# A change to a kernel

A Trainium2 kernel in raw Bass. Each change is traced through the code before it is run; then its result is given, and at the end why.

## The inputs

From the reference program:

~~~python
D_MODEL = 1024
BATCH = 1
SEQ = 256
DEPTH = 1
N_MEM = 256
SB_HEADS = 8
SB_HEAD_DIM = 64
SB_WIDTH = SB_HEADS * SB_HEAD_DIM
ML_HEADS = 4
ML_HEAD_DIM = 128
ML_WIDTH = ML_HEADS * ML_HEAD_DIM
ML_CONV = 4
ML_CHUNK = 128
XA_HEADS = 4
XA_HEAD_DIM = 128
XA_WIDTH = XA_HEADS * XA_HEAD_DIM
N_BRANCH = 3
D_FF = 2816
FF_CONV = 3
Q_BLOCK = 128
EPS = 1e-6
IN_SIZES = (SB_WIDTH, SB_WIDTH, SB_WIDTH, ML_WIDTH, ML_WIDTH, ML_WIDTH, ML_WIDTH,
            ML_HEADS, ML_HEADS, XA_WIDTH, N_BRANCH * D_MODEL)
IN_TOTAL = sum(IN_SIZES)
DEPTH_2 = 2
MEM_LEN = 256
HG_HEADS = 8
HG_KDIM = 128
HG_VDIM = 128
HG_QK_W = HG_HEADS * HG_KDIM
HG_WIDTH = HG_HEADS * HG_VDIM
HG_CHUNK = 64
MLA_HEADS = 8
MLA_NOPE = 64
MLA_ROPE = 32
MLA_VDIM = 64
MLA_WIDTH = MLA_HEADS * MLA_VDIM
MLA_Q_RANK = 256
MLA_KV_RANK = 128
ROPE_THETA = 10000.0
MEM_HEADS = 4
MEM_HDIM = 128
MEM_WIDTH = MEM_HEADS * MEM_HDIM
MIX_WIDTH = HG_WIDTH + MLA_WIDTH + MEM_WIDTH
IN_WIDTH = sum(IN_SIZES_2)
RMS_EPS = 1e-6
def setup_inputs(seed=0):
    out = dict(first_inputs(seed))
    for name, value in second_inputs(seed + 1).items():
        if name != "x":
            out[name + "_2"] = value
    return out
def setup_inputs(seed=0):
    import zlib
    import numpy as np
    out = dict(_drawn_inputs(seed))
    spreads = {}
    factors = {'g_mix': 3.499,
     'ml_conv_b': 8.0,
     'ml_b_i': 64.0,
     'ml_g_out': 8.0,
     'g_mem': 8.0,
     'xa_g_q': 8.0,
     'xa_g_k': 8.0,
     'g_ffn': 3.784,
     'ff_conv_b': 7.596,
     'mem_2': 6.149,
     'hgrn_lb_logits_2': 4.042,
     'hgrn_out_norm_2': 8.0,
     'mla_q_norm_2': 8.0,
     'mla_kv_norm_2': 8.0,
     'w_mla_uq_2': 4.52,
     'w_mla_uk_2': 5.019,
     'w_mla_uv_2': 2.892,
     'w_mem_k_2': 6.875,
     'w_mem_v_2': 5.94}
    for name, (base, spread) in spreads.items():
        noise = np.random.default_rng([zlib.crc32(name.encode()), seed]).standard_normal(out[name].shape)
        drawn = base * np.exp(spread * noise) if base else spread * noise
        out[name] = __import__('jax').numpy.asarray(drawn.astype(out[name].dtype))
    for name, factor in factors.items():
        out[name] = (out[name] * factor).astype(out[name].dtype)
    return out
~~~

## The kernel

This version passes the check below. Parts that the changes do not touch are left out, as marked.

~~~python
import contextlib
import math
import numpy as np
import concourse.bass as bass
from concourse import mybir
F32 = mybir.dt.float32
F32R = mybir.dt.float32r
U32 = mybir.dt.uint32
I32 = mybir.dt.int32
ALU = mybir.AluOpType
ACT = mybir.ActivationFunctionType
AX = mybir.AxisListType
P = 128
SEQ, DM = 256, 1024
NB = SEQ // P
KT = DM // P
# ... lines 17 to 23 left out
FT = D_FF // P
HG_H, HG_D = 8, 128
# ... lines 26 to 28 left out
TRI = P + P + P
HALVES = (64, 32, 16, 8, 4, 2, 1)
SMALL = HALVES[2:]
def constants():
# ... lines 33 to 56 left out
    at, n = {}, 0
    for name, a in parts.items():
        at[name] = (n, n + a.shape[1])
# ... lines 60 to 69 left out
    return np.ascontiguousarray(table), at, np.ascontiguousarray(tree.reshape(P, -1))
# ... lines 71 to 75 left out
PARAM_NAMES = {"block1": ("g_mix", "g_mem", "g_ffn", "ml_conv_w", "ml_conv_b"), "ffn": ("ff_conv_w", "ff_conv_b"),
               "heads": ("xa_g_q", "xa_g_k", "hgrn_out_norm_2", "mla_q_norm_2", "mla_kv_norm_2"), "logits": ("hgrn_lb_logits_2",)}
PARAMS = {"block1": 0, "ffn": 8 * KT, "heads": 8 * KT + 8 * FT, "logits": 8 * KT + 8 * FT + 10,
# ... lines 79 to 96 left out
def block1_groups(a):
    w = a["w_in"][0]
    o = {}
    at = 0
    for name, n in (("sbq", 512), ("sbk", 512), ("sbv", 512), ("mlq", 512), ("mlk", 512), ("mlv", 512),
                    ("mlo", 512), ("if", 8), ("xaq", 512), ("gate", 3 * DM)):
        o[name] = at
        at += n
# ... lines 105 to 122 left out
def layer_groups(a, L):
    w = a["w_in_2"][L]
    o = {}
    at = 0
    for name, n in (("hgq", DM), ("hgf", DM), ("hgi", DM), ("hgg", DM), ("ckv", Q_RANK + KV_RANK + ROPE),
                    ("mlag", 512), ("memq", 512), ("memg", 512)):
        o[name] = at
        at += n
# ... lines 131 to 140 left out
    at = [name for name, _ in groups].index("hgg0")
    groups[at:] = [("mlaout0", mlaout[0]), ("hgo0", []), ("hgg0", hg["hgg0"]), ("hgo1", []), ("hgg1", hg["hgg1"]), ("hgo2", []),
                   ("mlaout1", mlaout[1])]
# ... lines 144 to 151 left out
class Signals:
    def __init__(self, new):
# ... lines 154 to 252 left out
        self.mla_yh = new("mla_yh")
        self.mla_yl = new("mla_yl")
        self.hg_l = new("hg_l")
        self.hg_n = new("hg_n")
        self.hg_x = new("hg_x")
        self.hg_u = new("hg_u")
        self.hg_v = new("hg_v")
        self.hg_f = new("hg_f")
        self.hg_lt = new("hg_lt")
        self.hg_lh = new("hg_lh")
        self.hg_ll = new("hg_ll")
        self.hg_d = new("hg_d")
        self.hg_e = new("hg_e")
        self.hg_z = new("hg_z")
# ... lines 267 to 272 stand in the diff
        self.hg_sc = new("hg_sc")
        self.hg_yl = new("hg_yl")
        self.hg_sq = new("hg_sq")
        self.hg_ss = new("hg_ss")
        self.hg_r = new("hg_r")
        self.hg_y = new("hg_y")
        self.hg_yh = new("hg_yh")
        self.ln_v = new("ln_v")
        self.ln_r = new("ln_r")
        self.ln_s = new("ln_s")
        self.eps_ok = new("eps_ok")
        self.merged = new("merged")
STAGES1, STAGES2 = 6, 5
TURN1 = {"h": (0, 0), "ml": (4, 8), "merged": (6, 12), "ffn": (10, 20), "end": (14, 28)}
TURN2 = {"x": (0, 0), "c": (4, 8), "end": (6, 11)}
UNITS = 8
def stack_kernel(nc, a, out):
    groups = [((None, name), ps) for name, ps in block1_groups(a)]
    for L in range(LAYERS):
# ... lines 292 to 295 left out
    for key, ps in groups:
# ... lines 297 to 299 left out
        elif key[1] == "memq":
            runs = [((key[0], name), b, b + 2) for b in (0, 2) for name in ("memq", "memg")]
        elif key[1] == "hgi1":
            runs = [(key, 0, 3), ((key[0], "mlaout0"), 0, 2), (key, 3, 4)]
        elif key[1] in ("hgout1", "memg", "mlaout0"):
# ... lines 305 to 315 left out
    with ctx:
# ... lines 317 to 323 left out
        y_hi = sb("y_hi", [P, FT, SEQ], F32R)
        y_lo = sb("y_lo", [P, FT, SEQ], F32R)
# ... lines 326 to 333 left out
        stat = sb("stat", [P, 256])
# ... lines 335 to 339 left out
        mix = ctx.enter_context(nc.psum_tensor("mix", [P, 4, 512], F32))
# ... lines 341 to 344 left out
        cols2 = par[:, PARAMS["ffn"]:PARAMS["heads"]].rearrange("p (v k) -> p v k", k=2 * FT)
        cols3 = par[:, PARAMS["heads"]:PARAMS["logits"]]
# ... lines 347 to 352 left out
        def ar(at, *dims):
            v = arena[:, at:at + math.prod(dims)]
# ... lines 355 to 371 left out
            def link(ins):
                count[0] += 1
                ins.then_inc(sem, 1)
                eng.wait_ge(sem, count[0])
# ... lines 376 to 381 left out
        def bank(name, L=None):
            return proj[place[L, name] % 2][:, :, :]
        def tiles(name, L=None):
            return bank(name, L).rearrange("p b (j t) -> p (b j) t", t=SEQ)
        def stage(n, L):
            return s.mixed, n if L is None else STAGES1 + STAGES2 * L + n
# ... lines 388 to 421 left out
        AT, AC = ar(0, HG_H, TRI), ar(3072, 16, 32)
        HZ = [ar(4096 + n * 2048, 4, 2, SEQ) for n in range(2)]
        HQT, HKT, HV, HGT = ar(14336, 8, SEQ), ar(10240, 8, SEQ), ar(12288, NB, DM), ar(8192, 8, SEQ)
        LNG, LNB = ar(12288, DM), ar(13312, DM)
        LF_hi = y_hi[:, 0:8, :].rearrange("p k t -> p (k t)").rearrange("p (b d) -> p b d", b=NB)
        LF_lo = y_lo[:, 0:8, :].rearrange("p k t -> p (k t)").rearrange("p (b d) -> p b d", b=NB)
        C_hi, C_lo = y_hi[:, 8:11, :], y_lo[:, 8:11, :]
        MEM_hi, MEM_lo = y_hi[:, 14:22, :], y_lo[:, 14:22, :]
        TREE_IN = ar(12288, 2048)
        def halves(mul, u, i):
            l = 4 * (u % 2) + i
            half = P if l == 0 else HALVES[l - 1]
            heads = slice(u // 2 * 2, u // 2 * 2 + 2)
            z = HZ[u % 2][:, i, :, :].rearrange("p h t -> p (h t)").rearrange("p (n s x) -> p n s x", s=2, x=half)
            k, q = HKT[:, heads, :], HQT[:, heads, :]
            kq = bass.AP(tensor=k.tensor, offset=k.offset, ap=[k.ap[0], [2 * half, SEQ // half], [q.offset - k.offset + half, 2], [1, half]])
            return mul(z, z, kq, ALU.mult)
        def pair_of(v, p):
            return v[:, 2 * p:2 * p + 2, :]
        def both(v, b_step, n):
            return bass.AP(tensor=v.tensor, offset=v.offset, ap=[v.ap[0], [TRI, 2], [b_step, 2], [1, n]])
        block = ctx.enter_context(nc.Block())
        @block.sync
        def _(sp):
            for c, loads in enumerate(pieces):
                if c in (0, 2):
                    half = slice(c * KT // 4, c * KT // 4 + KT // 2)
                    sp.dma_start(MEM[:, half, :], a["mem"][:, half, :]).then_inc(s.mem_rest if c else s.mem_in, 16)
# ... lines 450 to 459 left out
            for c in range(2):
                cols = slice(c * 512, (c + 1) * 512)
                sp.wait_ge(s.ln_x, 4 * LAYERS - 1 + c)
                sp.dma_start(out[0, P:SEQ, cols], X[:, 1, cols]).then_inc(s.out_done, 16)
            sp.wait_ge(s.out_done, 48)
        @block.gpsimd
        def _(pool):
            pool.wait_ge(s.w_lo, 4 * SLOTS)
            pool.dma_start(TREE_IN[:, :], a["tree"]).then_inc(s.tree_in, 16)
            pool.dma_start(gout[:, :], a["ml_g_out"].rearrange("l h d -> l (h d)").to_broadcast([P, 512])).then_inc(s.rows_in, 16)
            pool.dma_start(posi[:, :], a["positions"]).then_inc(s.rows_in, 16)
            mem2 = a["mem_2"]
            pool.wait_ge(s.ml_s, 1)
            pool.dma_start(MEM2_AT[None], mem2).then_inc(s.mem2_in, 16)
            for L in range(LAYERS):
                if L + 1 < LAYERS:
                    pool.wait_ge(*(stage(6, None) if L == 0 else stage(STAGES2, L - 1)))
# ... lines 477 to 483 stand in the diff
                pool.dma_start(LNB[:, :], a["ln_b_2"][L:L + 1, :].to_broadcast([P, DM])).then_inc(s.ln_in, 16)
# ... lines 485 to 491 stand in the diff
                    pe.wait_ge(evac[g % 2], g // 2)
                o_feature, o_token = tiles(name, L), bank(name, L)
                total = sum(piece_dims(loads)[0] for loads in ps)
                seen = sum(piece_dims(loads)[0] for loads in ps[:begin_at])
                k0 = tile0 + seen
                for n in range(begin_at, end_at):
                    loads = ps[n]
                    slot = at[n] % SPLIT
                    pe.wait_ge(s.w_lo, at[n] + 1)
                    k, cols = piece_dims(loads)
                    if ready is not None:
                        ready(seen + k)
                    wh = whi[slot][:, 0:k * cols].rearrange("p (k c) -> p k c", c=cols)
                    wl = wlo[slot][:, 0:k * cols].rearrange("p (k c) -> p k c", c=cols)
                    last = None
                    if name.rstrip("0123456789") in FEATURE_MAJOR:
                        rows = min(cols, P)
                        for j in range(cols // rows):
                            o = o_feature[0:rows, j, :]
                            for i in range(k):
                                begin, end = seen + i == 0, seen + i == total - 1
                                wc = slice(j * rows, (j + 1) * rows)
                                mm(o, wh[:, i, wc], hi[:, k0 + i, :], start=begin and j % 2 == 0, stop=False, skip_group_check=True)
                                mm(o, wh[:, i, wc], lo[:, k0 + i, :], start=False, stop=False, skip_group_check=True)
                                last = mm(o, wl[:, i, wc], hi[:, k0 + i, :], start=False, stop=end, skip_group_check=True)
                    else:
                        for b in range(NB):
                            o = o_token[:, b, 0:cols]
                            tb = slice(b * P, (b + 1) * P)
                            for i in range(k):
                                begin, end = seen + i == 0, seen + i == total - 1
                                mm(o, hi[:, k0 + i, tb], wh[:, i, :], start=begin, stop=False)
                                mm(o, hi[:, k0 + i, tb], wl[:, i, :], start=False, stop=False)
# ... lines 525 to 530 stand in the diff
            def project_by_block(name, L, hi, lo, begin_at, half):
                ps, at, o_token = shape[L, name], number[L, name], bank(name, L)
                for b in range(NB):
                    tb = slice(b * P, (b + 1) * P)
                    k0 = sum(piece_dims(loads)[0] for loads in ps[:begin_at])
                    for n in range(begin_at, len(ps)):
                        pe.wait_ge(s.w_lo, at[n] + 1)
                        k, cols = piece_dims(ps[n])
                        wh = whi[at[n] % SPLIT][:, 0:k * cols].rearrange("p (k c) -> p k c", c=cols)
                        wl = wlo[at[n] % SPLIT][:, 0:k * cols].rearrange("p (k c) -> p k c", c=cols)
                        o = o_token[:, b, 0:cols]
                        for i in range(k):
                            end = n == len(ps) - 1 and i == k - 1
                            mm(o, hi[:, k0 + i, tb], wh[:, i, :], start=False, stop=False)
                            mm(o, hi[:, k0 + i, tb], wl[:, i, :], start=False, stop=False)
                            last = mm(o, lo[:, k0 + i, tb], wh[:, i, :], start=False, stop=end)
                        if b == NB - 1:
                            last.then_inc(s.w_used, 1)
                        elif n == len(ps) - 1:
                            last.then_inc(half, 1)
                        k0 += k
            def turn(n, src, tile0=0):
                for k in range(tile0, tile0 + n):
                    for b in range(NB):
                        last = nc.tensor.transpose(mix[:, k // 2, (k % 2) * SEQ + b * P:(k % 2) * SEQ + (b + 1) * P], src(k, b), ident)
                    if k % 2 or k == tile0 + n - 1:
# ... lines 557 to 576 left out
            def values(V, W, heads):
                for hh, h in enumerate(heads):
# ... lines 579 to 582 left out
            project("xak", None, MEM_hi, MEM_lo, ready=lambda k: pe.wait_ge(s.mem_lo, k))
# ... lines 584 to 609 left out
            for grp, more in enumerate((("mlq", "mlk"), ("mlv", "mlo"))):
# ... lines 611 to 615 left out
                for hh in range(4):
                    h = 4 * grp + hh
                    rows = slice(64 * (h % 2), 64 * (h % 2) + 64)
# ... lines 619 to 661 left out
            project("out00", None, y_hi, y_lo, 4)
# ... lines 663 to 668 left out
            project("out01", None, y_hi, y_lo, 4)
# ... lines 670 to 683 left out
            for c in range(2):
                project(f"out2{c}", None, y_hi, y_lo, 0)
            for c in range(2):
                project(f"gate1{c}", None, act_hi, act_lo)
            for c in range(2):
                project(f"out1{c}", None, y_hi, y_lo, 8)
# ... lines 690 to 694 left out
            project("o0", None, act_hi, act_lo, ready=lambda k: pe.wait_ge(s.merged_lo, k))
# ... lines 696 to 700 left out
            project("up0", None, act_hi, act_lo, ready=lambda k: pe.wait_ge(s.ffn_lo, k))
            for c in range(1, FT // 2):
                project(f"up{c}", None, act_hi, act_lo)
            project("down0", None, y_hi, y_lo, ready=lambda k: pe.wait_ge(s.ff_l, (k + 1) // 2))
            project("down1", None, y_hi, y_lo, part=(0, 5))
            def layer(L):
# ... lines 707 to 709 left out
                if L == 0:
                    pe.wait_ge(*out_of("down0", None))
                    turn(KT // 2, lambda k, b: X[:, b, k * P:(k + 1) * P], 0)
                    project("down1", None, y_hi, y_lo, part=(5, 11), half=s.tok_half)
                    project("memq", L, act_hi, act_lo, ready=x_ready, part=(0, 2))
# ... lines 715 to 717 left out
                    project("memq", L, act_hi, act_lo, ready=x_ready, part=(2, 4))
                    project("memg", L, act_hi, act_lo, part=(2, 4))
                else:
# ... lines 721 to 723 left out
                    for part in ((0, 2), (2, 4)):
                        project("memq", L, act_hi, act_lo, ready=x_ready, part=part)
# ... lines 726 to 736 left out
                for c in range(2):
                    project(f"memout{c}", L, y_hi, y_lo)
# ... lines 739 to 786 left out
                def turn_logs(half):
                    for b in range(NB):
                        for j in range(4):
                            last = nc.tensor.transpose(mix[:, 2 + b, j * P:(j + 1) * P], HL[:, 4 * half + j, b * P:(b + 1) * P], ident)
# ... lines 791 to 793 left out
                def decays(u, begin, end):
                    pair, four = u // 2, u % 2
                    if u % 4 == 0 and begin == 0:
                        pe.wait_ge(s.hg_ll, 4 * L + (4 if u else 2))
                    for i in range(begin, end):
                        n, h, b = 4 * u + i, 2 * pair + i // 2, i % 2
                        if n >= 2:
                            pe.wait_ge(s.hg_e, 32 * L + n - 1)
                        o = mix[:, n % 2, :]
                        levels = tree[:, b, 4 * four:4 * four + 4, :].rearrange("p l t -> p (l t)")
                        mm(o, LF_hi[:, b, h * P:(h + 1) * P], levels, start=True, stop=False)
                        mm(o, LF_lo[:, b, h * P:(h + 1) * P], levels, start=False, stop=True).then_inc(s.hg_d, 1)
                pe.wait_ge(s.hg_f, L + 1)
                turn_logs(0)
                pe.wait_ge(s.mla_yl, L + 1)
                project("mlaout0", L, y_hi, y_lo, 8, part=(0, 1))
                pe.wait_ge(s.mla_g, 2 * L + 2)
                decays(0, 0, 2)
                turn_logs(1)
                pe.wait_ge(*stage(4, L))
# ... lines 814 to 849 stand in the diff
                    pe.wait_ge(s.hg_at, 4 * L + p + 1)
                    if p % 2 == 0:
                        pe.wait_ge(*out_of(f"hgi{p // 2}", L))
                    if p < 3:
                        g = place[L, f"hgo{p}"]
                        pe.wait_ge(evac[g % 2], g // 2)
                    for hd in range(2):
                        h = 2 * p + hd
                        o = pair_bank(p)[:, 0, hd * SEQ:(hd + 1) * SEQ]
                        mm(o, HV[:, 0, h * P:(h + 1) * P], AT[:, h, 0:SEQ], start=True, stop=False)
                        last = mm(o[:, P:SEQ], HV[:, 1, h * P:(h + 1) * P], AT[:, h, SEQ:TRI], start=False, stop=True)
                    last.then_inc(s.hg_o, 1)
                def squares(p):
                    pe.wait_ge(s.hg_sq, 4 * L + p + 1)
                    mm(pair_bank(p)[:, 1, :], ones, pair_of(HKT, p), start=True, stop=True).then_inc(s.hg_ss, 1)
                def y_ready(k):
# ... lines 866 to 871 stand in the diff
                        gates(4)
                    elif u < 7:
                        gates(u + 1)
                    else:
                        project("mlaout1", L, y_hi, y_lo, 8, part=(0, 1))
                    decays(u, 2, 4)
                    if u == 4:
# ... lines 879 to 894 stand in the diff
                squares(3)
                project("hgout0", L, y_hi, y_lo, ready=y_ready, part=(1, 3))
                project("hgout1", L, y_hi, y_lo, part=(0, 1))
                project("hgout0", L, y_hi, y_lo, ready=y_ready, part=(3, 4))
                if L + 1 < LAYERS:
                    project("hgout1", L, y_hi, y_lo, part=(1, 4), half=s.tok_half)
                else:
                    project_by_block("hgout1", L, y_hi, y_lo, 1, s.tok_half)
                if L + 1 < LAYERS:
                    pe.wait_ge(s.mem2_ok, L + 2)
                    project("memk", L, MEM_hi, MEM_lo)
            pe.wait_ge(s.tree_ok, 1)
            for L in range(LAYERS):
                layer(L)
        @block.scalar
        def _(act):
# ... lines 911 to 941 left out
            def turned(what, L, n, dst, scale, at=0):
                banks, _ = TURN1[what] if L is None else TURN2[what]
                if L is not None:
                    banks += TURN1["end"][0] + TURN2["end"][0] * L
                for k in range(at, at + n):
# ... lines 947 to 960 left out
            def attend_out(i, PB, y0, gated):
                for n in range(2):
# ... lines 963 to 968 left out
                    fn(y_hi[:, y0 + 2 * n:y0 + 2 * n + 2, :], src, ACT.Copy).then_inc(s.at_yh, 1)
# ... lines 970 to 1032 left out
            for grp in range(2):
# ... lines 1034 to 1052 left out
                fn(y_hi[:, 4 + 2 * grp:6 + 2 * grp, :], mix[:, 0, :].rearrange("p (j t) -> p j t", t=SEQ), ACT.Copy).then_inc(s.sb_yh, 1)
# ... lines 1054 to 1060 left out
            def gate(br, c, before=None):
                if before is not None:
# ... lines 1063 to 1078 left out
            turned("ml", None, 4, y_hi[:, 8:12, :], lambda k: 1.0)
# ... lines 1080 to 1103 left out
            def hidden_upper(c):
                act.wait_ge(s.ff_m, c + 1)
                fn(y_hi[:, 2 * c:2 * c + 2, :], FG[c % 2], ACT.Copy).then_inc(s.ff_h, 1)
# ... lines 1107 to 1123 left out
            def layer(L):
# ... lines 1125 to 1152 left out
                leave("hgq0", L, HQT[:, 0:4, :])
# ... lines 1154 to 1166 left out
                def below_one(half):
                    h = slice(4 * half, 4 * half + 4)
                    act.wait_ge(*out_of(f"hgf{half}", L))
                    link(fn(HT[:, h, :], HF[:, h, :], ACT.Abs))
                    return fn(HT[:, h, :], HT[:, h, :], ACT.Exp, scale=-1.0)
                def below_bound(half):
                    h = slice(4 * half, 4 * half + 4)
                    act.wait_ge(s.hg_u, 2 * L + half + 1)
                    return fn(HX[:, h, :], HX[:, h, :], ACT.Exp, scale=-1.0)
                def shares(grp):
                    act.wait_ge(s.mla_m, 2 * L + grp + 1)
                    for hh in range(4):
                        for b, cols in enumerate((slice(0, P), slice(P, TRI))):
# ... lines 1180 to 1185 left out
                def latent_out(grp):
                    act.wait_ge(s.mla_g, 2 * L + grp + 1)
                    fn(y_hi[:, 8 + 2 * grp:10 + 2 * grp, :], LY[grp], ACT.Copy).then_inc(s.mla_yh, 1)
# ... lines 1189 to 1206 left out
                leave("hgq1", L, HQT[:, 4:8, :])
# ... lines 1208 to 1214 left out
                def log_forget(half):
                    act.wait_ge(s.hg_lt, 2 * L + half + 1)
                    for b in range(NB):
                        fn(LF_hi[:, b, half * 512:half * 512 + 512], mix[:, 2 + b, :], ACT.Copy).then_inc(s.hg_lh, 1)
                def keys(b, e):
                    act.wait_ge(s.hg_n, L + 1)
                    for j in range(b, e):
                        fn(HKT[:, j, :], HKT[:, j, :], ACT.Exp, bias=cur[:, 12 + j:13 + j]).then_inc(s.hg_x, 1)
                def weights(u, b, e):
                    if u >= 2 and b == 0:
                        act.wait_ge(s.hg_pr, 8 * L + u - 1)
                    for i in range(b, e):
                        act.wait_ge(s.hg_d, 32 * L + 4 * u + i + 1)
                        fn(HZ[u % 2][:, :, i // 2, (i % 2) * P:(i % 2 + 1) * P], mix[:, i % 2, :].rearrange("p (l t) -> p l t", l=4), ACT.Exp).then_inc(s.hg_e, 1)
                def pair_bank(p):
                    return bank(f"hgo{p}", L) if p < 3 else mix[:, 0:2, :]
                def square(p):
                    act.wait_ge(s.hg_o, 4 * L + p + 1)
                    fn(pair_of(HKT, p), pair_bank(p)[:, 0, :].rearrange("p (h t) -> p h t", h=2), ACT.Square).then_inc(s.hg_sq, 1)
                def sums(p):
                    act.wait_ge(s.hg_ss, 4 * L + p + 1)
                    act.wait_ge(s.hg_w, 4 * L + p + 1)
                    fn(pair_of(HKT, p), pair_bank(p)[:, 1, :].rearrange("p (h t) -> p h t", h=2), ACT.Copy).then_inc(out_of(f"hgo{p}", L)[0], 1)
                def rounded(p):
                    act.wait_ge(s.hg_y, 4 * L + p + 1)
                    fn(pair_of(y_hi, p), pair_of(HQT, p), ACT.Copy).then_inc(s.hg_yh, 1)
# ... lines 1241 to 1253 left out
                for u in range(1, UNITS):
# ... lines 1255 to 1282 left out
                link(logs(HKT[:, 0:4, :], HKT[:, 0:4, :]))
                roots(HKT[:, 0:4, :]).then_inc(s.hg_r, 2)
                square(2)
                nc.scalar.preload_act_table(ACT.Ln)
                split_until(ahead_of("mlaout1", L, 0))
# ... lines 1288 to 1290 left out
                logs(pair_of(HKT, 2), pair_bank(2)[:, 1, :].rearrange("p (h t) -> p h t", h=2)).then_inc(out_of("hgo2", L)[0], 1)
# ... lines 1292 to 1294 left out
                roots(pair_of(HKT, 2)).then_inc(s.hg_r, 1)
                split_until(ahead_of("mlaout1", L, 1))
# ... lines 1297 to 1299 left out
                link(logs(pair_of(HKT, 3), pair_bank(3)[:, 1, :].rearrange("p (h t) -> p h t", h=2)))
                roots(pair_of(HKT, 3)).then_inc(s.hg_r, 1)
# ... lines 1302 to 1312 left out
        def _(dve):
            tt, ts, stt = nc.vector.tensor_tensor, nc.vector.tensor_scalar, nc.vector.scalar_tensor_tensor
            copy = nc.vector.tensor_copy
            split = [0]
            def split_until(n):
                while split[0] < n:
# ... lines 1319 to 1321 left out
                    tt(wlo[c % SPLIT][:, 0:w], raw[c % SLOTS][:, 0:w], f32(whi[c % SPLIT][:, 0:w]), ALU.subtract).then_inc(s.w_lo, 1)
# ... lines 1323 to 1328 left out
            def turned(what, L, n, hi, lo, scale, at=0, each=None):
                _, ntiles = TURN1[what] if L is None else TURN2[what]
                if L is not None:
                    ntiles += TURN1["end"][1] + TURN2["end"][1] * L
                for k in range(at, at + n):
                    if k % 2 == 0:
                        dve.wait_ge(s.tr_hi, ntiles + min(k + 2, at + n))
                    src = mix[:, k // 2, (k % 2) * SEQ:(k % 2 + 1) * SEQ]
                    if scale is None:
                        last = tt(lo[:, k, :], src, f32(hi[:, k, :]), ALU.subtract)
                    else:
                        last = stt(lo[:, k, :], src, scale(k), f32(hi[:, k, :]), ALU.mult, ALU.subtract)
                    if each is not None:
# ... lines 1342 to 1354 left out
            def attend_out(i, PB, y0, gate):
                for n in range(2):
                    hs = slice(2 * n, 2 * n + 2)
                    src = mix[:, n, :].rearrange("p (h t) -> p h t", h=2)
                    if gate is not None:
# ... lines 1360 to 1363 left out
                    y = slice(y0 + 2 * n, y0 + 2 * n + 2)
                    last = tt(y_lo[:, y, :], src, f32(y_hi[:, y, :]), ALU.subtract)
# ... lines 1366 to 1376 left out
            def mem_lower(tiles):
                for k in tiles:
                    if k % 2 == 0:
                        dve.wait_ge(s.mem_hi, k + 2)
                    stt(MEM_lo[:, k, :], MEM[:, k, :], cols1[:, 1, k:k + 1], f32(MEM_hi[:, k, :]), ALU.mult, ALU.subtract).then_inc(s.mem_lo, 1)
# ... lines 1382 to 1406 left out
            tt(LBX[:, 0:8], logits[:, 0, :], logits[:, 1, :], ALU.subtract)
            tt(LBX[:, 8:16], logits[:, 1, :], logits[:, 0, :], ALU.subtract).then_inc(s.lb_a, 1)
            nc.vector.memset(cur[:, 4:12], NEG)
            nc.vector.memset(cur[:, 12:20], 0.0)
            copy(cur[:, 0:1], cols3[:, 2:3])
            copy(cur[:, 1:3], cols3[:, 4:6])
            copy(cur[:, 3:4], cols3[:, 8:9])
            dve.wait_ge(s.rows_in, 32)
            posf, ang, k = stat[:, 128:130], stat[:, 130:162], stat[:, 162:194]
            link(copy(posf, posi[:, :]))
# ... lines 1417 to 1420 left out
            link(copy(turns[:, :], k))
            link(copy(k, turns[:, :]))
            for part in TURN_PARTS:
                link(stt(ang, k, -part, ang, ALU.mult, ALU.add))
# ... lines 1425 to 1433 left out
            link(stt(LBX, LBX, 0.0, LBL, ALU.max, ALU.add))
            ts(lb[:, :, :].rearrange("p v k -> p (v k)"), LBX, -1.0, None, ALU.mult)
            attend_out(0, XP, 0, None).then_inc(s.mixed, 1)
            def convolve(taps):
                for d in taps:
                    for j in range(8):
                        if d == 0:
                            last = ts(CV[:, j, :], PRE[:, j, :], cols1[:, 6, j:j + 1], cols1[:, 7, j:j + 1], ALU.mult, ALU.add)
                        else:
                            last = stt(CV[:, j, d:SEQ], PRE[:, j, 0:SEQ - d], cols1[:, 6 - d, j:j + 1], CV[:, j, d:SEQ], ALU.mult, ALU.add)
# ... lines 1444 to 1446 left out
            for grp, more in enumerate((("mlq", "mlk"), ("mlv", "mlo"))):
# ... lines 1448 to 1451 left out
                link(tt(SBB, SBB, SBA, ALU.subtract))
# ... lines 1453 to 1464 left out
                y = slice(4 + 2 * grp, 6 + 2 * grp)
                tt(y_lo[:, y, :], mix[:, 0, :].rearrange("p (j t) -> p j t", t=SEQ), f32(y_hi[:, y, :]), ALU.subtract)\
# ... lines 1467 to 1470 left out
            copy(ROWS[0][0:8, :], tiles("if")[0:8, 0, :]).then_inc(out_of("if", None)[0], 1)
# ... lines 1472 to 1479 left out
            link(stt(LF.rearrange("p (b h) -> p b h", b=NB), IF[:, :, 4:8], 0.0, l8, ALU.min, ALU.subtract))
# ... lines 1481 to 1484 left out
            tt(acol.rearrange("p (b h) -> p b h", b=NB), IF[:, :, 0:4], mix[:, 2, 0:8].rearrange("p (b h) -> p b h", b=NB), ALU.subtract)
# ... lines 1486 to 1488 left out
            for n in range(8):
                d = 1 << n
                copy(r4[dst][:, 0:d], r4[src][:, 0:d])
# ... lines 1492 to 1497 left out
            copy(emt, mix[:, 2, 16:24])
# ... lines 1499 to 1503 left out
            def branch(br, c):
                name, cols = f"out{br}{c}", slice(c * 512, (c + 1) * 512)
# ... lines 1506 to 1517 left out
            link(stt(MLW, mix[:, 0:4, 0:TRI], ML_D ** -0.5, MLD, ALU.mult, ALU.mult))
# ... lines 1519 to 1541 left out
            turned("ml", None, 4, y_hi[:, 8:12, :], y_lo[:, 8:12, :], None).then_inc(s.mixed, 1)
            split_until(pieces_until("gate21", None))
            dve.wait_ge(s.mem2_hi, 1)
            tt(MEM_lo, MEM2_AT[None], f32(MEM_hi), ALU.subtract).then_inc(s.mem2_ok, 1)
# ... lines 1546 to 1567 left out
            def hidden_lower(c):
                dve.wait_ge(s.ff_h, c + 1)
                y = slice(2 * c, 2 * c + 2)
                tt(y_lo[:, y, :], FG[c % 2], f32(y_hi[:, y, :]), ALU.subtract).then_inc(s.ff_l, 1)
            for c in range(FT // 2):
# ... lines 1573 to 1577 left out
                for d in (1, 2):
                    for j in range(4):
                        t = 2 * c + j % 2 + FT * (j // 2)
                        u = FU[c % 2][:, j, d:SEQ]
                        last = stt(u, tiles(name)[:, j, 0:SEQ - d], cols2[:, 2 - d, t:t + 1], u, ALU.mult, ALU.add)
# ... lines 1583 to 1590 left out
            def layer(L):
# ... lines 1592 to 1632 left out
                for b in range(NB):
# ... lines 1634 to 1640 left out
                    tt(t1, r[0], r[1], ALU.subtract)
# ... lines 1642 to 1650 left out
                    tt(k1, v[0], v[1], ALU.subtract)
                    link(tt(k2, v[2], v[3], ALU.add))
                    last = copy(LK[:, b, :, NOPE:QK_D], over(t, MLA_H))
                last.then_inc(s.mla_r, 1)
                if L + 1 < LAYERS:
                    dve.wait_ge(s.mem2_hi, L + 2)
                    tt(MEM_lo, MEM2_AT[L], f32(MEM_hi), ALU.subtract).then_inc(s.mem2_ok, 1)
                def bound_gap(half):
                    dve.wait_ge(*out_of(f"hgf{half}", L))
                    h = slice(4 * half, 4 * half + 4)
                    for j in range(4 * half, 4 * half + 4):
                        last = ts(HX[:, j, :], HF[:, j, :], cur[:, 4 + j:5 + j], None, ALU.subtract)
                    link(last)
                    stt(HX[:, h, :], HX[:, h, :], -1.0, HX[:, h, :], ALU.mult, ALU.max).then_inc(s.hg_u, 1)
# ... lines 1665 to 1667 left out
                def maxima(grp):
                    dve.wait_ge(s.mla_s, 2 * L + grp + 1)
                    link(stt(LS, mix[:, 0:4, 0:TRI], QK_D ** -0.5, over(cst("hide"), 4), ALU.mult, ALU.add))
# ... lines 1671 to 1682 left out
                def latent_lower(grp, signal):
                    dve.wait_ge(s.mla_yh, 2 * L + grp + 1)
                    y = slice(8 + 2 * grp, 10 + 2 * grp)
                    tt(y_lo[:, y, :], LY[grp], f32(y_hi[:, y, :]), ALU.subtract).then_inc(signal, 1)
                def logs_lower(half):
                    for b in range(NB):
                        dve.wait_ge(s.hg_lh, 4 * L + 2 * half + b + 1)
                        cols = slice(half * 512, half * 512 + 512)
                        tt(LF_lo[:, b, cols], mix[:, 2 + b, :], f32(LF_hi[:, b, cols]), ALU.subtract).then_inc(s.hg_ll, 1)
# ... lines 1692 to 1695 left out
                link(stt(HT, HF, 0.0, HT, ALU.min, ALU.subtract))
# ... lines 1697 to 1702 left out
                for j in range(HG_H):
                    last = ts(HL[:, j, :], HF[:, j, :], cur[:, 4 + j:5 + j], 0.0, ALU.subtract, ALU.min)
# ... lines 1705 to 1708 left out
                link(tt(HX, HX, HL, ALU.subtract))
                tt(HL, HT, HX, ALU.add).then_inc(s.hg_f, 1)
                split_until(ahead_of("hgi0", L, 2))
                latent_gated(1)
                split_until(ahead_of("hgi0", L, 3))
                logs_lower(0)
                latent_lower(1, s.mixed)
                split_until(ahead_of("hgi1", L, 0))
                dve.wait_ge(s.mla_pt, 2 * L + 2)
                tt(HKT, HT, HF, ALU.subtract).then_inc(s.hg_n, 1)
                logs_lower(1)
                dve.wait_ge(*done("mlaout0", L))
                tt(X[:, :, 0:512], bank("mlaout0", L), X[:, :, 0:512], ALU.add).then_inc(out_of("mlaout0", L)[0], 1)
                split_until(ahead_of("hgi1", L, 1))
                def factors(u):
                    dve.wait_ge(s.hg_e, 32 * L + 4 * u + 4)
# ... lines 1725 to 1732 stand in the diff
                        dve.wait_ge(s.hg_cp, 8 * L + u)
                    pair = u // 2
                    heads = slice(2 * pair, 2 * pair + 2)
                    ac = AC[:, 4 * pair:4 * pair + 4, :]
# ... lines 1737 to 1753 stand in the diff
                    dve.wait_ge(s.hg_cp, 8 * L + 2 * p + 2)
                    for j in range(4):
                        rows = slice(32 * j, 32 * j + 32)
                        last = copy(both(AT[rows, heads, 32 * j:32 * j + 32], SEQ, 32), AC[rows, 4 * p:4 * p + 4, :].rearrange("p (h b) t -> p h b t", b=2))
                    last.then_inc(s.hg_at, 1)
                def gated(p):
                    dve.wait_ge(s.hg_sq, 4 * L + p + 1)
                    o = bank(f"hgo{p}", L)[:, 0, :] if p < 3 else mix[:, 0, :]
                    tt(pair_of(HQT, p), o.rearrange("p (h t) -> p h t", h=2), pair_of(HGT, p), ALU.mult).then_inc(s.hg_w, 1)
                def scaled(p):
                    dve.wait_ge(s.hg_r, 4 * L + max(p + 1, 2))
                    dve.wait_ge(s.hg_w, 4 * L + p + 1)
                    stt(pair_of(HQT, p), pair_of(HQT, p), cur[:, 0:1], pair_of(HKT, p), ALU.mult, ALU.mult).then_inc(s.hg_y, 1)
                def lower(p):
                    dve.wait_ge(s.hg_yh, 4 * L + p + 1)
                    tt(pair_of(y_lo, p), pair_of(HQT, p), f32(pair_of(y_hi, p)), ALU.subtract).then_inc(s.hg_yl, 1)
                for u in range(UNITS):
                    if u == 5:
                        dve.wait_ge(*out_of("hgg0", L))
                        gated(0)
                    if u == 6:
                        gated(1)
                    factors(u)
# ... lines 1777 to 1783 stand in the diff
                    if u in (2, 4, 6):
                        diagonal(u // 2 - 1)
                    if u in (1, 2, 3):
                        split_until(ahead_of("hgg0", L, u - 1))
                    if u == 4:
                        split_until(ahead_of("hgg1", L, 0))
                    if u in (5, 6):
                        split_until(ahead_of("hgg1", L, u - 3))
                keep(UNITS - 1)
                dve.wait_ge(*out_of("hgg1", L))
                gated(2)
                scaled(0)
                diagonal(3)
                lower(0)
                split_until(ahead_of("mlaout1", L, 0))
                scaled(1)
                dve.wait_ge(*done("mlaout1", L))
                tt(X[:, :, 512:1024], bank("mlaout1", L), X[:, :, 512:1024], ALU.add).then_inc(out_of("mlaout1", L)[0], 1)
                lower(1)
                gated(3)
                scaled(2)
                split_until(ahead_of("mlaout1", L, 1))
                lower(2)
                split_until(ahead_of("hgout0", L, 0))
                scaled(3)
                lower(3)
                add_to_x("hgout0", L)
                def normed(b):
# ... lines 1812 to 1820 stand in the diff
                        stt(X[:, b, cols], X[:, b, cols], r, LNB[:, cols], ALU.mult, ALU.add).then_inc(s.ln_x, 1)
                st = stat[:, 128:152].rearrange("p (b c s) -> p b c s", b=NB, c=2)
                dve.wait_ge(*out_of("hgout0", L))
                for b in range(NB):
                    nc.vector.bn_stats(st[:, b, 0, :], X[:, b, 0:512])
                if L + 1 < LAYERS:
                    copy(cur[:, 0:1], cols3[:, 3:4])
                    copy(cur[:, 1:3], cols3[:, 6:8])
                    copy(cur[:, 3:4], cols3[:, 9:10])
                    copy(cur[:, 4:20], lb[:, :, :].rearrange("p v k -> p (v k)"))
                split_until(pieces_until("hgout1", L))
                for b in range(NB):
                    if b:
                        dve.wait_ge(*done("hgout1", L))
# ... lines 1835 to 1874 left out
~~~

## The check

Each version is built for the chip and then run in the instruction-level simulator with its race detector on. The run must end, and the outputs must be finite and agree with the reference within bounds. A version can fail by a data race, a semaphore race, a deadlock, NaN or inf, wrong values, a read of memory that it has not written, or a refusal by the build. The simulator fills memory that was never written with NaN and refuses most reads of bytes that still belong to an earlier tile.

## Change 1, to the kernel above

~~~diff
--- before.py
+++ after.py
@@ -267,6 +267,7 @@
         self.hg_zero = new("hg_zero")
         self.hg_pr = new("hg_pr")
         self.hg_cp = new("hg_cp")
+        self.hg_outer = new("hg_outer")
         self.hg_at = new("hg_at")
         self.hg_o = new("hg_o")
         self.hg_w = new("hg_w")
@@ -477,7 +478,7 @@
                     pool.dma_start(MEM2_AT[L], mem2).then_inc(s.mem2_in, 16)
                 pool.wait_ge(s.hg_lt, 2 * L + 2)
                 pool.wait_ge(s.hg_n, L + 1)
-                pool.wait_ge(s.hg_z, 8 * L + 1)
+                pool.wait_ge(s.hg_z, 32 * L + 4)
                 nc.gpsimd.memset(arena[:, 0:3584], 0.0).then_inc(s.hg_zero, 1)
                 pool.wait_ge(s.hg_o, 4 * L + 4)
                 pool.dma_start(LNG[:, :], a["ln_g_2"][L:L + 1, :].to_broadcast([P, DM])).then_inc(s.ln_in, 16)
@@ -485,7 +486,7 @@
         @block.tensor
         def _(pe):
             mm = nc.tensor.matmul
-            def project(name, L, hi, lo, tile0=0, ready=None, part=None, half=None):
+            def project(name, L, hi, lo, tile0=0, ready=None, part=None, half=None, amid=None):
                 g, ps, at = place[L, name], shape[L, name], number[L, name]
                 begin_at, end_at = part or (0, len(ps))
                 if g >= 2 and begin_at == 0:
@@ -525,6 +526,8 @@
                                 last = mm(o, lo[:, k0 + i, tb], wh[:, i, :], start=False, stop=end)
                             if half is not None and n == len(ps) - 1 and b == 0:
                                 last.then_inc(half, 1)
+                            if amid is not None and b == 0:
+                                amid()
                     last.then_inc(s.w_used, 1)
                     k0 += k
                     seen += k
@@ -814,36 +817,46 @@
                 project("mlaout0", L, y_hi, y_lo, 8, part=(1, 2))
                 decays(0, 2, 4)
                 project("hgi1", L, act_hi, act_lo, part=(3, 4))
-                def products(u):
-                    pair, four = u // 2, u % 2
-                    pe.wait_ge(s.hg_z, 8 * L + u + 1)
+                def inner(u, levels):
                     low = 0 if u == UNITS - 1 else 2
-                    if 0 < u < UNITS - 1:
-                        pe.wait_ge(s.hg_cp, 8 * L + u)
-                    elif u == 0:
-                        pe.wait_ge(s.hg_ll, 4 * L + 4)
-                    Z = HZ[u % 2]
                     for hd in range(2):
-                        h = 2 * pair + hd
-                        if four == 0:
-                            z = Z[:, 0, hd, :]
-                            last = mm(mix[:, 2, hd * P:(hd + 1) * P], z[:, 0:P], z[:, P:SEQ], start=True, stop=True)
-                            for b in range(NB):
-                                z = Z[:, 1, hd, b * P:(b + 1) * P]
-                                at = SEQ + (2 * hd + b) * 64
-                                mm(mix[0:64, 2, at:at + 64], z[:, 0:64], z[:, 64:P], start=True, stop=True)
-                                z, at = Z[:, 2, hd, b * P:(b + 1) * P], (2 * hd + b) * 32
-                                for n in range(2):
-                                    mm(mix[64 * n:64 * n + 32, 3, at:at + 32], z[:, 64 * n:64 * n + 32], z[:, 64 * n + 32:64 * n + 64], start=True, stop=True)
-                        for l in ((3,) if four == 0 else (4, 5, 6, 7, 8)):
-                            zk, zq = (Z[:, l % 4, hd, :],) * 2 if l < 8 else (HKT[:, h, :], HQT[:, h, :])
-                            at_bank, at = (3, P) if l == 3 else (low, (l - 4) * P) if l < 8 else (low + 1, 0)
+                        h = 2 * (u // 2) + hd
+                        for l in levels:
+                            zk, zq = (HZ[u % 2][:, l % 4, hd, :],) * 2 if l < 8 else (HKT[:, h, :], HQT[:, h, :])
+                            at_bank, at = (3, (l // 8 + 1) * P) if l in (3, 8) else (low, (l - 4) * P)
                             at += hd * 64
                             for b in range(NB):
                                 for j in range(4):
                                     t = slice(b * P + 32 * j, b * P + 32 * j + 32)
                                     last = mm(mix[32 * j:32 * j + 32, at_bank, at + 32 * b:at + 32 * b + 32], zk[:, t], zq[:, t], start=True, stop=True)
-                    last.then_inc(s.hg_pr, 1)
+                    return last
+                def outer_products(u):
+                    pe.wait_ge(s.hg_z, 32 * L + 4 * u + 4)
+                    if u:
+                        pe.wait_ge(s.hg_cp, 8 * L + u)
+                    else:
+                        pe.wait_ge(s.hg_ll, 4 * L + 4)
+                    inner(u, (8,))
+                    Z = HZ[0]
+                    for hd in range(2):
+                        z = Z[:, 0, hd, :]
+                        mm(mix[:, 2, hd * P:(hd + 1) * P], z[:, 0:P], z[:, P:SEQ], start=True, stop=True)
+                        for b in range(NB):
+                            z = Z[:, 1, hd, b * P:(b + 1) * P]
+                            at = SEQ + (2 * hd + b) * 64
+                            mm(mix[0:64, 2, at:at + 64], z[:, 0:64], z[:, 64:P], start=True, stop=True)
+                            z, at = Z[:, 2, hd, b * P:(b + 1) * P], (2 * hd + b) * 32
+                            for n in range(2):
+                                mm(mix[64 * n:64 * n + 32, 3, at:at + 32], z[:, 64 * n:64 * n + 32], z[:, 64 * n + 32:64 * n + 64], start=True, stop=True)
+                    inner(u, (3,)).then_inc(s.hg_pr, 1)
+                def early_products(u):
+                    pe.wait_ge(s.hg_z, 32 * L + 4 * u + 2)
+                    pe.wait_ge(s.hg_outer, 4 * L + u // 2 + 1)
+                    inner(u, (4, 5))
+                def late_products(u):
+                    pe.wait_ge(s.hg_z, 32 * L + 4 * u + 4)
+                    pe.wait_ge(s.hg_cp, 8 * L + u)
+                    inner(u, (6, 7)).then_inc(s.hg_pr, 1)
                 def pair_bank(p):
                     return bank(f"hgo{p}", L) if p < 3 else mix[:, 0:2, :]
                 def outputs(p):
@@ -866,6 +879,8 @@
                     pe.wait_ge(s.hg_yl, 4 * L + k // 2)
                 for u in range(1, UNITS):
                     decays(u, 0, 2)
+                    if u % 2 == 0:
+                        early_products(u - 1)
                     if u < 4:
                         gates(u - 1)
                     elif u == 4:
@@ -879,16 +894,19 @@
                         squares(0)
                     if u in (3, 5):
                         outputs(u // 2 - 1)
-                    products(u - 1)
+                    if u % 2:
+                        outer_products(u - 1)
+                    else:
+                        late_products(u - 1)
                     if u == 3:
                         gates(3)
                     if u == 4:
                         gates(5)
                     if u == 6:
                         squares(1)
+                early_products(UNITS - 1)
                 outputs(2)
-                products(UNITS - 1)
-                project("mlaout1", L, y_hi, y_lo, 8, part=(1, 2))
+                project("mlaout1", L, y_hi, y_lo, 8, part=(1, 2), amid=lambda: late_products(UNITS - 1))
                 squares(2)
                 outputs(3)
                 project("hgout0", L, y_hi, y_lo, ready=y_ready, part=(0, 1))
@@ -1725,8 +1743,15 @@
                     if u % 2 == 0:
                         dve.wait_ge(s.hg_x, 8 * L + u + 2)
                     for i in range(4):
-                        last = halves(tt, u, i)
-                    last.then_inc(s.hg_z, 1)
+                        if u % 2 and i == 2:
+                            keep_widest(u - 1)
+                        halves(tt, u, i).then_inc(s.hg_z, 1)
+                def keep_widest(u):
+                    heads = slice(u, u + 2)
+                    dve.wait_ge(s.hg_pr, 8 * L + u + 1)
+                    if u == 0:
+                        dve.wait_ge(s.hg_zero, L + 1)
+                    copy(AT[:, heads, P:SEQ], mix[:, 2, 0:SEQ].rearrange("p (h t) -> p h t", h=2)).then_inc(s.hg_outer, 1)
                 def keep(u):
                     dve.wait_ge(s.hg_pr, 8 * L + u + 1)
                     if u == UNITS - 1:
@@ -1737,17 +1762,18 @@
                     def masked(l, src):
                         return nc.vector.copy_predicated(ac, over(level[:, l - 3, :], 4), src.rearrange("p (n t) -> p n t", n=4))
                     if u % 2 == 0:
-                        copy(AT[:, heads, P:SEQ], mix[:, 2, 0:SEQ].rearrange("p (h t) -> p h t", h=2))
                         copy(both(AT[0:64, heads, 64:P], SEQ, 64), mix[0:64, 2, SEQ:512].rearrange("p (h b t) -> p h b t", h=2, b=2))
                         for n in range(2):
                             rows = slice(64 * n, 64 * n + 32)
                             copy(both(AT[rows, heads, 64 * n + 32:64 * n + 64], SEQ, 32), mix[rows, 3, 0:P].rearrange("p (h b t) -> p h b t", h=2, b=2))
-                        last = masked(3, mix[:, 3, P:2 * P])
+                        link(masked(3, mix[:, 3, P:2 * P]))
+                        last = masked(8, mix[:, 3, 2 * P:3 * P])
                     else:
                         low = 0 if u == UNITS - 1 else 2
                         for l in range(4, 8):
-                            link(masked(l, mix[:, low, (l - 4) * P:(l - 3) * P]))
-                        last = masked(8, mix[:, low + 1, 0:P])
+                            last = masked(l, mix[:, low, (l - 4) * P:(l - 3) * P])
+                            if l < 7:
+                                link(last)
                     last.then_inc(s.hg_cp, 1)
                 def diagonal(p):
                     heads = slice(2 * p, 2 * p + 2)
@@ -1777,7 +1803,6 @@
                     if u == 0:
                         split_until(ahead_of("mlaout0", L, 0))
                     if u == 1:
-                        dve.wait_ge(s.hg_zero, L + 1)
                         split_until(ahead_of("hgi1", L, 3))
                     if u:
                         keep(u - 1)
@@ -1812,9 +1837,9 @@
                     r, x = stat[:, 76 + b:77 + b], X[:, b, :]
                     dve.wait_ge(s.ln_in, 32 * L + 32)
                     dve.wait_ge(s.ln_v, 2 * L + b + 1)
+                    stt(x, x, stat[:, 72 + 2 * b:73 + 2 * b], LNG, ALU.subtract, ALU.mult).then_inc(s.ln_s, 1)
                     dve.wait_ge(s.ln_r, 2 * L + b + 1)
                     nc.vector.reciprocal(r, r).then_inc(s.ln_s, 1)
-                    stt(x, x, stat[:, 72 + 2 * b:73 + 2 * b], LNG, ALU.subtract, ALU.mult).then_inc(s.ln_s, 1)
                     dve.wait_ge(s.ln_s, 4 * L + 2 * b + 2)
                     for c in range(2):
                         cols = slice(c * 512, (c + 1) * 512)
~~~

### Trace

1. Hunks in order.
- Signals: a new semaphore `hg_outer`.
- Pool: the arena memset now waits for `hg_z` at 32L+4.
- `project`: a new `amid` callback after block 0 of a token-major piece.
- PE: `products` becomes `inner`, `outer_products` (even u), `early_products` and `late_products` (odd u). They touch `mix` banks 2 and 3 (bank 0 for u=7), `HZ`, `HKT`, `HQT`, `hg_z`, `hg_cp`, `hg_outer` and `hg_pr`.
- PE loop: early runs after `decays(u, 0, 2)`. At the tail, late(7) runs inside `mlaout1`.
- DVE: `halves` increments `hg_z` four times per unit. `keep_widest` moves the bank 2 columns 0:256 copy into `factors`. Level 8 moves to the even keep, bank 3 columns 256:384.
- DVE: the `hg_zero` wait moves into `keep_widest(0)`.
- `normed`: the `stt` is placed before the `ln_r` wait and the reciprocal.

2. Counts of `hg_z`. Unit u adds 4, so a layer adds 32. Pool's 32L+4 means all four halves of unit 0. `outer_products(0)` waits for 4. `early_products(1)` waits for 6, which is unit 1's i=0,1, and `l % 4` for l=4,5 gives exactly those slices. Late(1) waits for 8; late(7) waits for 32. The counts agree.

3. Counts of `hg_pr` and `hg_outer`. PE order is outer(0), early(1), late(1), outer(2) and so on, with one `hg_pr` each from outer and late: 1, 2, 3 up to 8. The wait `8 * L + u - 1` in `weights` still covers unit u-2, so `HZ` is not overwritten early. `hg_outer` grows by 4 per layer; early(1) needs 4L+1 and early(7) needs 4L+4. Both match.

4. Can the moved level 8 read `HKT` too soon? `factors` on even u waits for `hg_x` at 8L+u+2, which is both heads of the pair, before its `hg_z` increments, and outer waits for all four of those. `square(p)` overwrites `HKT` only after `hg_o`. In bank 3, l=3 gives columns 128:256 and l=8 gives 256:384; the keep reads the same ranges. The two masked copies into `ac` are linked. Closed.

5. Zeroing. The memset covers arena 0:3584, which holds `AT` and `AC`. `keep_widest(0)` waits for `hg_zero` before its first `AT` write, and `keep(0)` follows it on the same queue. Pool needs only unit 0's increments, issued before that wait. No cycle and no lost zeroing.

6. Does `factors(u)` deadlock on the embedded `keep_widest(u-1)`? It needs `hg_pr` 8L+u from outer(u-1). For u=1, PE runs decays(1, 2, 4), then outer(0), which needs only `hg_z` 4 and `hg_ll`. For u=7, outer(6) is in the last loop trip, before early(7). Late(u) needs `hg_cp` u from `keep(u-1)`, whose own `hg_pr` wait is met by outer(u-1). No cycle.

7. Tail: late(7) now sits behind the `w_lo` wait of `mlaout1` piece 1, while DVE's `keep(7)` blocks before `split_until(ahead_of("mlaout1", L, 0))`. Is piece 1 split earlier? The body of `ahead_of` is left out. The printed order bounds it: `done("mlaout0")` is waited for after only `ahead_of("hgi1", L, 0)` and before `ahead_of("hgi1", L, 1)`. The run order hgi1 0,1,2, mlaout0 0,1 therefore requires a reach of four pieces. At u=6, `ahead_of("hgg1", L, 3)` then covers `mlaout1` 0 and 1, so this is not a deadlock. `amid` fires once, because part (1,2) has one piece, and its target is `mix`, not the `proj` banks.

8. `normed`: the `stt` needs the mean, `LNG` and X, covered by `ln_v` and `ln_in`. The final `ln_s` wait still requires both increments. It closes on the printed lines.

9. Banks. Does early(1) share a bank with a live reader? `low` is 2 for u=1,3,5, so l=4 and l=5 write `mix[:, 2, 0:256]`, all four quadrants. The waits are `hg_z` 32L+6 and `hg_outer` 4L+1. At that point DVE has finished only `keep_widest(0)`. It still has halves i=2,3 and `keep(0)`, which reads `mix[0:64, 2, SEQ:512]`: bank 2, columns 256:512, partitions 0 to 63. The columns differ from early's, but the 2 KiB bank and quadrants 0 and 1 are the same.

10. Does another wait order them? Before early(1), PE runs outer(0) and decays(2, 0, 2); those decays wait for `hg_e` up to 32L+8, which is ACT's unit 1. `weights(1)` has no wait on a keep. `hg_cp` 8L+1, the mark that `keep(0)` has finished, is waited for only in late(1), after early. In the other direction, `keep(0)` waits for `hg_pr` 8L+1, from before early. Nothing orders the pair. The removed `products` waited for `hg_cp` before its first write into bank 2.

11. Is the distance in time enough? Two halves stand between the `hg_outer` increment and the keep; early is 32 matmuls plus the semaphore latency, and PE may arrive late from decays. Overlap is plausible in every layer at u=1,3,5. The Trainium skill's PSUM page says a TensorE write and a VectorE access to one bank and quadrant collide even at disjoint columns, with no arbitration. The passing code respects this: `turned` on DVE waits for `min(k + 2, at + n)`, both halves of a bank, and `gated` waits for `hg_sq` before reading the bank ACT reads.

12. At u=7, `low` is 0. Its decay readers finished before `factors(7)`, and `keep(6)` reads banks 2 and 3, so that unit is clean.

13. Weighing: counts, masks, zeroing and the tail all hold, and the values would come out right by bytes. The one fault is the unordered pair early(u) write and `keep(u-1)` read in bank 2 for u=1,3,5. The forecast is a PSUM bank conflict reported as a race; the remaining doubt is whether the detector compares by bank or by bytes.

Verdict before the run: it fails with a data race (chance of passing: 27 in 100).

### Result

The version failed with a data race.

~~~text
PsumBankConflict: PSUM bank conflict (core 0): PE WRITE(mix) and the earlier DVE READ(mix) both use PSUM bank 6, partitions 0-31, and nothing orders them: the earlier instruction is DVE instruction #639 and engine PE is only synchronized with DVE instructions through #634.
Prior Instruction I-11171 : DVE TensorCopy wait:S[hg_pr]>=1 out=[dt.float32@arena_set+64:[[16384, 64], [384, 2], [256, 2], [1, 64]]] in=[dt.float32@mix_set+1280:[[2048, 64], [1, 256]]] 
Current Instruction I-5166 :  PE Matmult wait:S[hg_outer]>=1 out=[dt.float32@mix_set+1024:[[2048, 32], [1, 32]]] in=[dt.float32@arena_set+6144:[[16384, 128], [1, 32]], dt.float32@arena_set+6144:[[16384, 128], [1, 32]]] start_tensor_calc=True stop_tensor_calc=True tile_size=(128, 32) tile_position=(0, 0) 
~~~

## Trying a fix

Step 9 found this pair. The blocked write is the first matmul of `early_products(1)` after `hg_outer` >= 1, at column 0 of `mix` bank 2. DVE #639 is the `keep(0)` copy at byte 1280, column 256, outside DVE's synchronized range through #634. Move that copy into `keep_widest` for every even unit.

~~~diff
--- before.py
+++ after.py
@@ -1752,5 +1752,6 @@
                     if u == 0:
                         dve.wait_ge(s.hg_zero, L + 1)
-                    copy(AT[:, heads, P:SEQ], mix[:, 2, 0:SEQ].rearrange("p (h t) -> p h t", h=2)).then_inc(s.hg_outer, 1)
+                    copy(AT[:, heads, P:SEQ], mix[:, 2, 0:SEQ].rearrange("p (h t) -> p h t", h=2))
+                    copy(both(AT[0:64, heads, 64:P], SEQ, 64), mix[0:64, 2, SEQ:512].rearrange("p (h b t) -> p h b t", h=2, b=2)).then_inc(s.hg_outer, 1)
                 def keep(u):
                     dve.wait_ge(s.hg_pr, 8 * L + u + 1)
@@ -1763,5 +1764,4 @@
                         return nc.vector.copy_predicated(ac, over(level[:, l - 3, :], 4), src.rearrange("p (n t) -> p n t", n=4))
                     if u % 2 == 0:
-                        copy(both(AT[0:64, heads, 64:P], SEQ, 64), mix[0:64, 2, SEQ:512].rearrange("p (h b t) -> p h b t", h=2, b=2))
                         for n in range(2):
                             rows = slice(64 * n, 64 * n + 32)
~~~

Both reads of bank 2 now precede the `hg_outer` increment, and the even `keep` reads only bank 3, which early products never write. The count stays four per layer. The moved copy still follows the `hg_zero` wait and needs only `outer_products`, so no cycle is added. The remaining risk is a fault hidden so far, most likely in the tail around `amid` or in the left-out lines that feed `normed`. Chance of passing: 88 in 100.

The patched version passed the check.

The pass confirms that the bank 2 reads now precede `hg_outer`; no run was made on a chip. The 1280 in the message, called a byte above, counts float32 elements: 1280 is 2 * 512 + 256, which is column 256 of `mix` bank 2. The patch cures the fault: `early_products` may still start before `keep` ends. It gives up one copy's head start, since `early_products` and halves 2 and 3 of each odd unit now follow that copy on DVE. No run tested the `normed` or `amid` hunk alone.

## Why change 1 failed

The deciding rule is that a PE write and a DVE read of the same PSUM bank and partitions need an order, whatever their columns. It comes from the checker's message. Before the change, `products(1)` waited for `hg_cp` before its first write into bank 2, and `keep(0)` raises `hg_cp` only after its last read.

A chip is exposed too (not run): the Trainium skill's PSUM page measures TensorE-write with VectorE access in one bank and quadrant as `PSUM_COLLISION`, disjoint columns included, whenever the two overlap in time.

The trace in hindsight. The forecast was right, by the real cause. Steps 9 and 10 decided it, and they hold.

Step 11 is incomplete in "Two halves stand between": at u=1 `split_until(ahead_of("hgi1", L, 3))` also stands before `keep(0)`. If #634 is the `hg_outer` copy, as is likely, four DVE instructions lie between it and #639.

Step 5 is false in "Pool needs only unit 0's increments": Pool also waits for `hg_lt` 2L+2 and `hg_n` L+1.

Step 7 inferred the reach of `ahead_of` from order, since its body is left out.

The first result settles step 13's doubt: for a PE write and a DVE read in PSUM the detector compares banks and partitions, not bytes. The patched version's pass is consistent with the closures of the tail and of `normed` in steps 7 and 8.

To carry over. When a PE write is released by a new, earlier semaphore, list every earlier read or write by another engine in that PSUM bank and quadrant, at any column, and check that this increment or another wait orders the PE write after each of them.
